# A change to a kernel

A Trainium2 kernel in raw Bass. Each change is traced through the code before it is run; then its result is given, and at the end why.

## The inputs

From the reference program:

~~~python
D_MODEL = 2048
BATCH = 1
SEQ = 512
DEPTH = 1
MIX_WIDTH = D_MODEL
ATTN_WIDTH = MIX_WIDTH // 2
POOL_WIDTH = MIX_WIDTH - ATTN_WIDTH
HEAD_DIM = 64
N_ATTN_HEADS = ATTN_WIDTH // (2 * HEAD_DIM)
ROT_DIM = HEAD_DIM // 4
ROPE_THETA = 500000.0
POOL_WINDOWS = (2, 4, 8, 16)
N_POOL_GROUPS = len(POOL_WINDOWS)
POOL_GROUP = POOL_WIDTH // N_POOL_GROUPS
IN_WIDTH = 4 * ATTN_WIDTH + 2 * POOL_WIDTH
Q_BLOCK = 128
EPS = 1e-6
kernel_name = 'hybrid_diffattn_pool_block'
_drawn_inputs = setup_inputs
def setup_inputs(seed: int = 0) -> dict:
    key = jax.random.key(seed)
    ks = jax.random.split(key, 14)
    nrm = jax.random.normal
    f32 = jnp.float32
    x = nrm(ks[0], (BATCH, SEQ, D_MODEL), f32)
    norm_w = 1.0 + 0.02 * nrm(ks[1], (DEPTH, D_MODEL), f32)
    w_in = nrm(ks[2], (DEPTH, D_MODEL, IN_WIDTH), f32) * D_MODEL ** -0.5
    q_norm_w = 1.0 + 0.02 * nrm(ks[3], (DEPTH, HEAD_DIM), f32)
    k_norm_w = 1.0 + 0.02 * nrm(ks[4], (DEPTH, HEAD_DIM), f32)
    lambda_q1 = 0.1 * nrm(ks[5], (DEPTH, HEAD_DIM), f32)
    lambda_k1 = 0.1 * nrm(ks[6], (DEPTH, HEAD_DIM), f32)
    lambda_q2 = 0.1 * nrm(ks[7], (DEPTH, HEAD_DIM), f32)
    lambda_k2 = 0.1 * nrm(ks[8], (DEPTH, HEAD_DIM), f32)
    subln_w = 1.0 + 0.02 * nrm(ks[9], (DEPTH, 2 * HEAD_DIM), f32)
    w_pool = nrm(ks[10], (DEPTH, N_POOL_GROUPS, POOL_GROUP, POOL_GROUP), f32) * POOL_GROUP ** -0.5
    pool_scale = 1.0 + 0.02 * nrm(ks[11], (DEPTH, POOL_WIDTH), f32)
    w_out = nrm(ks[12], (DEPTH, MIX_WIDTH, D_MODEL), f32) * MIX_WIDTH ** -0.5
    return {'x': x, 'norm_w': norm_w, 'w_in': w_in, 'q_norm_w': q_norm_w, 'k_norm_w': k_norm_w,
            'lambda_q1': lambda_q1, 'lambda_k1': lambda_k1, 'lambda_q2': lambda_q2, 'lambda_k2': lambda_k2,
            'subln_w': subln_w, 'w_pool': w_pool, 'pool_scale': pool_scale, 'w_out': w_out}
def setup_inputs(seed=0):
    import zlib
    import numpy as np
    out = dict(_drawn_inputs(seed))
    spreads = {}
    factors = {'norm_w': 3.41,
     'q_norm_w': 7.305,
     'k_norm_w': 8.0,
     'lambda_q1': 8.0,
     'lambda_q2': 3.2,
     'lambda_k2': 4.922,
     'subln_w': 8.0,
     'pool_scale': 8.0}
    for name, (base, spread) in spreads.items():
        noise = np.random.default_rng([zlib.crc32(name.encode()), seed]).standard_normal(out[name].shape)
        drawn = base * np.exp(spread * noise) if base else spread * noise
        out[name] = __import__('jax').numpy.asarray(drawn.astype(out[name].dtype))
    for name, factor in factors.items():
        out[name] = (out[name] * factor).astype(out[name].dtype)
    return out
~~~

## The kernel

This version passes the check below. Parts that the changes do not touch are left out, as marked.

~~~python
import math
from contextlib import ExitStack
import concourse.bass as bass
from concourse import mybir
F32 = mybir.dt.float32
F32R = mybir.dt.float32r
U8 = mybir.dt.uint8
ALU = mybir.AluOpType
ACT = mybir.ActivationFunctionType
AX_X = mybir.AxisListType.X
P = 128
HEAD_DIM = 64
N_WINDOWS = 4
EPS = 1e-6
LAMBDA_INIT = 0.2
PAD = 8
RAW_SLOTS = 4
W_SLOTS = 4
def hybrid_block(nc, x, x_cols, norm_w, w_in, q_norm_w, k_norm_w, lq1, lk1, lq2, lk2, subln_w, w_pool,
                 pool_scale, w_out, identity, pair_ones, rope_cos, rope_sin, inv_count, out):
    SEQ, D = x.shape
    KT = D // P
    ST = SEQ // P
    A = w_in.shape[1] // 6
    GC = 256
    ROUNDS = A // GC
    UNITS, HALVES = 20, 40
    G_UNITS, G_HALVES = 4, 8
    V_UNITS, V_HALVES = 16, 32
    IN_HALVES = HALVES * (ROUNDS + 1) - G_HALVES
    NC = 512
    KP = KT // 2
    SH = SEQ // 2
    HN = D // 2
    PASSES = 7
    P_HALVES = 2 * KP
    START = 1
    ITEMS = 2 * ST
    SCALE = 1.0 / math.sqrt(HEAD_DIM)
    XW = SEQ + 2 * PAD
    Q, GA, U, GP, K = range(5)
    COLUMNS = (0, 3 * A, 4 * A, 5 * A, A)
    GROUP_BANK = (2, 0, 2, 0, 0)
    V_COLUMN, POOL_BANK = 2 * A, 2
    with ExitStack() as ctx:
        def sb(name, shape, dt=F32):
            return ctx.enter_context(nc.sbuf_tensor(name, shape, dt))
        def sem(name):
            return ctx.enter_context(nc.semaphore(name))
        ARENA = (2 * KT + KT) * SEQ * 4 + RAW_SLOTS * 4096 + 2 * W_SLOTS * 2048 + 3 * 8192 + 2 * 4096 + 2 * 8192 + 21120 + 2 * 2048
        at0 = -(-nc.sbuf_base // 64) * 64
        sb("arena", [P, at0 - nc.sbuf_base + ARENA], U8)
        place = [at0]
        def fixed(name, shape, dt=F32, at=None):
            offset = place[0] if at is None else at
            size = 4
            for n in shape[1:]:
                size *= n
            if at is None:
                place[0] += size
            return nc.alloc_sbuf_tensor_at(name, shape, dt, offset=offset), offset
        h_hi, h_hi_at = fixed("h_hi", [P, KT, SEQ], F32R)
        h_lo, h_lo_at = fixed("h_lo", [P, KT, SEQ], F32R)
        mixed, mixed_at = fixed("mixed", [P, KT * SEQ])
        raw, _ = fixed("raw", [P, RAW_SLOTS, 1024])
        w_hi, _ = fixed("w_hi", [P, W_SLOTS, 512], F32R)
        w_lo, _ = fixed("w_lo", [P, W_SLOTS, 512], F32R)
        q_stack, q_stack_at = fixed("q_stack", [P, 2, 2, SEQ], F32R)
        kh_twice, _ = fixed("kh_twice", [P, 2, 2, SEQ], F32R)
        kl_twice, _ = fixed("kl_twice", [P, 2, 2, SEQ], F32R)
        diff, diff_at = fixed("diff", [P, 2, 2, SEQ], F32R)
        at_hi, at_hi_at = fixed("at_hi", [P, ST, SEQ], F32R)
        at_lo, _ = fixed("at_lo", [P, ST, SEQ], F32R)
        work, work_at = fixed("work", [P, 5 * 2 * XW])
        wp_raw, wp_raw_at = fixed("wp_raw", [P, 512])
        inv_cnt, inv_cnt_at = fixed("inv_cnt", [P, SEQ])
        assert place[0] == at0 + ARENA
        wp_lo, _ = fixed("wp_lo", [P, 512], F32R, at=wp_raw_at)
        wp_hi, _ = fixed("wp_hi", [P, 512], F32R, at=inv_cnt_at)
        wp_hi, wp_lo = wp_hi[:, :], wp_lo[:, :]
        diff_hi, diff_lo = diff[:, 0], diff[:, 1]
        wide_b, _ = fixed("wide_b", [P, KP - RAW_SLOTS, HN], at=at_hi_at)
        tall, _ = fixed("tall", [P, KP, HN], at=q_stack_at)
        corner, _ = fixed("corner", [P, 2, HN], at=work_at)
        form_sum, _ = fixed("form_sum", [P, KP, SH], at=work_at + 8192)
        x_rows, _ = fixed("x_rows", [P, ST, D], at=q_stack_at)
        x_left, _ = fixed("x_left", [P, 2, 2, HN], at=h_hi_at + KP * SEQ * 4)
        x_right, _ = fixed("x_right", [P, 2, 2, HN], at=h_lo_at + KP * SEQ * 4)
        sq_hi, sq_lo = q_stack[:, 0], q_stack[:, 1]
# ... lines 90 to 93 left out
        head_out = sb("head_out", [P, SEQ])
        gate = sb("gate", [P, 2, SEQ])
        rstd_row = sb("rstd_row", [P, SEQ])
        eps_row = sb("eps_row", [P, SEQ])
# ... lines 98 to 123 left out
        ps = ctx.enter_context(nc.psum_tensor("ps", [P, 8, 512], F32))
        S0, TB, OB = 4, 6, 7
        OUT_BANKS = ((0, 1, 2, 3), (S0, S0 + 1, TB, OB))
        PASS_FRESH = (True, True, True, True, False, True, True)
        PASS_WIDE = (False, True, True, False, True, False, True)
        PASS_LANDED = (0, 16, 16, 16, 32, 16, 48)
        x_turned = mixed[:, :].rearrange("p (k n) -> p k n", k=KT)
        mixed_t = mixed[:, :].rearrange("p (k n) -> p k n", k=KT)
        def block_of(row, col, pair):
            return mixed_t[:, col * KP + 2 * pair:col * KP + 2 * pair + 2, row * SH:(row + 1) * SH]
        def sum_of(pair):
            return form_sum[:, 2 * pair:2 * pair + 2, :]
        def form_fp32(p, pair):
            if p == 0 and pair == KP // 2 - 1:
                return wk(2)[:, :, 0:SH]
            return (block_of(0, 1, pair), block_of(0, 0, pair), sum_of(pair), block_of(0, 1, pair),
                    sum_of(pair), block_of(1, 0, pair), block_of(1, 1, pair))[p]
        def form_pair(split, p, pair):
            at = (p % 2) * (KP // 2) + pair
            return split[:, at, :].rearrange("p (j s) -> p j s", j=2)
        def form_tile(split, p, j, i):
            at = (p % 2) * (KP // 2) + j // 2
            return split[:, at, (j % 2) * SH + i * P:(j % 2) * SH + (i + 1) * P]
        def w_tile(p, j):
            if not PASS_WIDE[p]:
                return tall[:, j, :]
            return raw[:, j, :] if j < RAW_SLOTS else wide_b[:, j - RAW_SLOTS, :]
        def x_part(row, col, b):
            return (x_left, x_right)[col][:, row, b % 2, (b // 2) * NC:(b // 2 + 1) * NC]
        def corner_part(b):
            return corner[:, b % 2, (b // 2) * NC:(b // 2 + 1) * NC]
        eps_diag, ones_f32 = probs[:, 0, :], gate[:, 0, 0:P]
        rstd_line = head_out[0:1, :]
        def wk(i):
            return work[:, i * 2 * XW:(i + 1) * 2 * XW].rearrange("p (c n) -> p c n", c=2)[:, :, PAD:PAD + SEQ]
        def wk_cols(i, a, b):
            return work[:, i * 2 * XW:(i + 1) * 2 * XW].rearrange("p (c n) -> p c n", c=2)[:, :, a:b]
        def twice(t):
            return t[:, :].unsqueeze(1).to_broadcast([P, 2, SEQ])
# ... lines 163 to 172 left out
        q_moved = [sem(f"q_moved{h}") for h in range(2)]
        q_low_ready, squares_low_ready = sem("q_low_ready"), sem("squares_low_ready")
        x_squared, x_logged, x_rms_ready = sem("x_squared"), sem("x_logged"), sem("x_rms_ready")
        h_hi_ready, h_lo_ready = sem("h_hi_ready"), sem("h_lo_ready")
        setup_step, lam_summed, lam_exped = sem("setup_step"), sem("lam_summed"), sem("lam_exped")
        raw_in = [sem(f"raw_in{i}") for i in range(RAW_SLOTS)]
        w_hi_ready, w_lo_ready, w_used = sem("w_hi_ready"), sem("w_lo_ready"), sem("w_used")
        wp_in, inv_in, scale_in = sem("wp_in"), sem("inv_in"), sem("scale_in")
        squares_ready, squares_summed, log_ready, rstd_ready = (
            sem("squares_ready"), sem("squares_summed"), sem("log_ready"), sem("rstd_ready"))
        qk_normed, dve_step = sem("qk_normed"), sem("dve_step")
        qk_rotated, qk_hi_ready, k_low_ready = sem("qk_rotated"), sem("qk_hi_ready"), sem("k_low_ready")
        evacuated = sem("evacuated")
        v_hi_ready, v_lo_ready, pool_placed = sem("v_hi_ready"), sem("v_lo_ready"), sem("pool_placed")
        scored, max_ready, exp_done, attn_ready = sem("scored"), sem("max_ready"), sem("exp_done"), sem("attn_ready")
# ... lines 188 to 205 left out
        def w_block(row, col, j):
            return w_out_rows[:, row * KP + j, col * HN:(col + 1) * HN]
        def x_block(tensor, row, col):
            return tensor[:, 2 * row:2 * row + 2, col * HN:(col + 1) * HN]
        def w_ring(u):
            part, jp = divmod(u, KP // 2)
            return w_out_rows[:, KP + 2 * jp:KP + 2 * jp + 2, part * NC:(part + 1) * NC]
        def p_halves(p, j, part):
            return IN_HALVES + P_HALVES * p + (part * KP + j if p == 0 else 2 * j + part) + 1
        def form_count(p, pair):
            return (KP // 2) * p + pair + 1
        def before(m):
            return HALVES - G_HALVES + m
        def v_tile(t, b, part):
            rows = v_all[:, (part * KP + 4 * b) * SEQ:(part * KP + 4 * b + 4) * SEQ].rearrange("p (h n) -> p h n", h=4)
            return rows[:, :, t * P:(t + 1) * P]
        def v_bank(t, b):
            return ps[:, 4 * b + t, :].rearrange("p (h d) -> p h d", h=4)
        def wait_bank(engine, p, b):
            if b % 2 == 0:
                engine.wait_ge(bank_done, 2 * p + b // 2 + 1)
            else:
                engine.wait_ge(w_used, p_halves(p, KP - 1, b // 2))
        block = ctx.enter_context(nc.Block())
        @block.sync
        def _(sp):
            def load_x_cols(n, a, b):
                sp.dma_start(x_turned[:, a:b, :], x_col_tiles[:, a:b, :]).then_inc(x_in[n], 16)
            def load_x_row(t):
                sp.dma_start(x_rows[:, t, :], x_tiles[:, t, :]).then_inc(x_row_in[t], 16)
            def load_v(u):
                b, kp = divmod(u, KP)
                sp.dma_start(raw[:, u % RAW_SLOTS, :].rearrange("p (k n) -> p k n", k=2),
                             w_in_rows[:, 2 * kp:2 * kp + 2, V_COLUMN + b * NC:V_COLUMN + (b + 1) * NC]
                             ).then_inc(raw_in[u % RAW_SLOTS], 16)
            def load_in(g, j, rnd):
                sp.dma_start(raw[:, j, :].rearrange("p (k n) -> p k n", k=4),
                             w_in_rows[:, 4 * j:4 * j + 4, rnd * GC + COLUMNS[g]:rnd * GC + COLUMNS[g] + GC]
                             ).then_inc(raw_in[j], 16)
            def load_ring(u):
                sp.dma_start(raw[:, u % RAW_SLOTS, :].rearrange("p (k n) -> p k n", k=2), w_ring(u)
                             ).then_inc(raw_in[u % RAW_SLOTS], 16)
            def load_wide(j):
                sp.dma_start(w_tile(1, j), w_block(0, 0, j)).then_inc(wide_in[j], 16)
            def load_x(row, col):
                sp.dma_start((x_left, x_right)[col][:, row], x_block(x_tiles, row, col)
                             ).then_inc(x_part_in[2 * row + col], 16)
            def store(row, col):
                sp.dma_start(x_block(out_tiles, row, col), (x_left, x_right)[col][:, row]).then_inc(out_stored, 16)
# ... lines 255 to 281 left out
            def move_k(rnd):
                sp.wait_ge(qk_hi_ready, rnd * 6 + 2)
                sp.dma_start(kh_twice[64:128, 0].bitcast(F32), kh_twice[0:64, 0].bitcast(F32)).then_inc(k_moved, 16)
                sp.dma_start(kh_twice[0:64, 1].bitcast(F32), kh_twice[64:128, 1].bitcast(F32)).then_inc(k_moved, 16)
                sp.wait_ge(k_low_ready, rnd * 2 + 2)
                sp.dma_start(kl_twice[64:128, 0].bitcast(F32), kl_twice[0:64, 0].bitcast(F32)).then_inc(k_moved, 16)
                sp.dma_start(kl_twice[0:64, 1].bitcast(F32), kl_twice[64:128, 1].bitcast(F32)).then_inc(k_moved, 16)
            def move_q(rnd, h):
                sp.wait_ge(q_low_ready, rnd * 4 + 2 * h + 1)
                sp.dma_start(q_stack[64:128, 0, h].bitcast(F32), q_low[0:64, h].bitcast(F32)).then_inc(q_moved[h], 16)
                sp.wait_ge(q_low_ready, rnd * 4 + 2 * h + 2)
                sp.dma_start(q_stack[0:64, 1, h].bitcast(F32), q_low[64:128, h].bitcast(F32)).then_inc(q_moved[h], 16)
            def sp_round(r, last_round=False):
# ... lines 295 to 360 left out
            def add_wide(p, j, row, col):
                pool.wait_ge(w_lo_ready, p_halves(p, j, 1))
                pool.dma_start(w_tile(p, j), w_block(row, col, j), accum_op=ALU.add).then_inc(wide_added[j], 16)
# ... lines 364 to 373 left out
        def _(pe):
# ... lines 375 to 377 left out
            def products(dst, pairs, first, final):
                for i, (lhs, rhs) in enumerate(pairs):
                    last = nc.tensor.matmul(dst, lhs, rhs, start=first and i == 0,
                                            stop=final and i == len(pairs) - 1, skip_group_check=True)
                return last
            def seq_tile(split, k, t):
                return split[:, k, t * P:(t + 1) * P]
            def v_half(v):
# ... lines 386 to 396 left out
                pe.wait_ge(w_lo_ready, v + 1)
                for t in range(ST):
                    last = products(ps[:, 4 * b + t, :], [(seq_tile(h_hi, k, t), w_lo[:, slot, :])], False, k == KT - 1)
                last.then_inc(w_used, 1)
            def in_half(hk, slot, bank, used):
                pe.wait_ge(w_hi_ready, used)
                for kk in range(2):
                    k = 2 * hk + kk
                    for c in range(2):
                        wcol = slice(kk * GC + c * P, kk * GC + (c + 1) * P)
                        products(ps[:, bank + c, :],
                                 [(w_hi[:, slot, wcol], h_hi[:, k, :]), (w_hi[:, slot, wcol], h_lo[:, k, :])],
                                 k == 0, False)
                pe.wait_ge(w_lo_ready, used)
                for kk in range(2):
                    k = 2 * hk + kk
                    for c in range(2):
                        wcol = slice(kk * GC + c * P, kk * GC + (c + 1) * P)
                        last = products(ps[:, bank + c, :], [(w_lo[:, slot, wcol], h_hi[:, k, :])],
                                        False, k == KT - 1)
                last.then_inc(w_used, 1)
            def out_half(h):
                p, hj = divmod(h, P_HALVES)
                part, j = divmod(hj, KP) if p == 0 else divmod(hj, 2)[::-1]
                slot = h % W_SLOTS
                if j % 2 == 0 and (part == 0 or p == 0):
                    pe.wait_ge(form_lo_ready, form_count(p, j // 2))
                pe.wait_ge(w_lo_ready, IN_HALVES + h + 1)
                for i in range(2):
                    b = 2 * part + i
                    bank = OUT_BANKS[p % 2][b]
                    if j == 0 and p >= 2:
                        pe.wait_ge(bank_read, 4 * (p - 2) + b + 1)
                    if j == 0 and p == 3:
                        pe.wait_ge(first_copied, b + 1)
                    hi, lo = form_tile(h_hi, p, j, i), form_tile(h_lo, p, j, i)
                    last = products(ps[:, bank, :],
                                    [(hi, w_hi[:, slot, :]), (lo, w_hi[:, slot, :]), (hi, w_lo[:, slot, :])],
                                    j == 0 and PASS_FRESH[p], j == KP - 1)
                    if j == KP - 1 and i == 0:
                        last.then_inc(bank_done, 1)
                last.then_inc(w_used, 1)
            def pe_round(r, last_round=False):
                for m in range(8, 8 + HALVES):
                    g, hk = divmod(m - 8, G_HALVES)
                    if hk == 0 and g == Q:
                        pe.wait_ge(pool_mixed, r * 2 + START)
                    if hk == 0 and g == GA:
                        pe.wait_ge(qk_normed, r * 3 + 1)
                    if hk == 0 and g == U:
                        pe.wait_ge(qk_normed, r * 3 + 3)
                    if hk == 0 and g == GP:
                        pe.wait_ge(evacuated, r * 3 + 1 + START)
                    if hk == 0 and g == K:
                        pe.wait_ge(evacuated, r * 3 + 3 + START)
                    if last_round and g == K:
                        if hk == 4:
                            pe.wait_ge(pool_mixed, ROUNDS * 2 + START)
                        out_half(2 * hk)
                        out_half(2 * hk + 1)
                    else:
                        in_half(hk, m % W_SLOTS, GROUP_BANK[g], r * HALVES + before(m) + 1)
                    if m in (9, 17):
                        n = int(m == 17)
                        pe.wait_ge(squares_low_ready, r * 4 + n + 1)
                        if n == 0:
                            pe.wait_ge(v_lo_ready, 2 * ST)
                            pe.wait_ge(rstd_ready, r * 4 + START)
                        else:
                            pe.wait_ge(qk_normed, r * 3 + 1)
                        for c in range(2):
                            last = products(ps[:, S0 + c, :], [(ones_pair_r[:, :], sq_hi[:, c, :]),
                                                               (ones_pair_r[:, :], sq_lo[:, c, :])], True, True)
                        last.then_inc(squares_summed, 1)
                    i, odd = divmod(m - 24, 2)
                    if 0 <= i < ITEMS and not odd:
                        h, t = divmod(i, ST)
                        if t == 0:
                            pe.wait_ge(q_moved[h], r * 32 + 32)
                        if i == 0:
                            pe.wait_ge(k_moved, r * 64 + 64)
                            pe.wait_ge(rstd_ready, r * 4 + 2 + START)
                        else:
                            pe.wait_ge(exp_done, r * (2 * ITEMS) + 2 * i)
                        for c in range(2):
                            stacked = q_stack[:, c, h, t * P:(t + 1) * P]
                            last = products(ps[:, S0 + c, :], [(stacked, kh_twice[:, c, h, :]),
                                                               (stacked, kl_twice[:, c, h, :])], True, True)
                        last.then_inc(scored, 1)
                    i, odd = divmod(m - 27, 2)
                    if 0 <= i < ITEMS and not odd:
                        pe.wait_ge(attn_ready, r * ITEMS + i + 1)
                        if i == 0:
                            pe.wait_ge(ident_in, 16)
                        else:
                            pe.wait_ge(at_lo_ready, r * ITEMS + i)
                        for t in range(ST):
# ... lines 494 to 496 left out
                    if m in (35, 43):
                        h = int(m == 43)
                        pe.wait_ge(at_lo_ready, r * ITEMS + ST * (h + 1))
                        pe.wait_ge(head_normed, r * 2 + h + START)
                        for t in range(ST):
                            hi = v_all[:, (2 * r + h) * SEQ + t * P:(2 * r + h) * SEQ + (t + 1) * P]
# ... lines 503 to 513 left out
                    if m == 39:
                        pe.wait_ge(evacuated, r * 3 + 2 + START)
                        pe.wait_ge(diff_lo_ready, r + 1 + START)
                        pe.wait_ge(wp_lo_ready, r + 1 + START)
                        for c in range(2):
                            for k in range(2):
# ... lines 520 to 531 left out
            pe.wait_ge(eps_row_ready, 1)
            for hk in range(G_HALVES):
                in_half(hk, hk % W_SLOTS, GROUP_BANK[K], V_HALVES + hk + 1)
            for r in range(ROUNDS - 1):
                pe_round(r)
            pe_round(ROUNDS - 1, last_round=True)
            pe.wait_ge(rstd_ready, ROUNDS * 4 + START)
            pe.wait_ge(exp_done, ROUNDS * (2 * ITEMS))
            pe.wait_ge(head_normed, ROUNDS * 2 + START)
            for h in range(P_HALVES, PASSES * P_HALVES):
                out_half(h)
        @block.scalar
        def _(act):
            act.dma_start(nw[:, :], norm_w).then_inc(nw_in, 16)
            act.dma_start(ident[:, :], identity).then_inc(ident_in, 16)
            nc.scalar.preload_act_table_set(LN_EXP)
            act.sem_inc(rstd_ready, START)
            act.wait_ge(setup_step, 1)
            def x_high(q):
                act.wait_ge(x_in[q if q < 2 else 1 + q // 2], 16)
                for kk in range(2):
                    k = 2 * q + kk
                    nc.scalar.activation(h_hi[:, k, :], x_turned[:, k, :], ACT.Copy,
                                         scale=nw[:, k:k + 1]).then_inc(h_hi_ready, 1)
            def x_stats(t):
                if t:
                    act.wait_ge(x_squared, t)
                act.wait_ge(x_row_in[t], 16)
                nc.scalar.activation(at_hi[:, :, :].rearrange("p t n -> p (t n)"), x_rows[:, t, :], ACT.Square,
                                     accum_out=x_ss[:, t:t + 1]).then_inc(x_squared, 1)
                if t == ST - 1:
                    act.wait_ge(x_squared, ST)
                    nc.scalar.activation(x_rms[:, :], x_ss[:, :], ACT.Ln, bias=eps_t[:, :],
                                         scale=1.0 / D).then_inc(x_logged, 1)
                    act.wait_ge(x_logged, 1)
                    nc.scalar.activation(x_rms[:, :], x_rms[:, :], ACT.Exp, scale=-0.5).then_inc(x_rms_ready, 1)
            def split_first(n):
                unit, part = divmod(n, 2)
                if part == 0:
                    act.wait_ge(raw_in[unit % RAW_SLOTS], (unit // RAW_SLOTS + 1) * 16)
                if n >= W_SLOTS:
                    act.wait_ge(w_used, n - W_SLOTS + 1)
                nc.scalar.copy(w_hi[:, n % W_SLOTS, :], raw[:, unit % RAW_SLOTS, part * 512:part * 512 + 512]
                               ).then_inc(w_hi_ready, 1)
            def split_high(m, r):
                unit, part = divmod(m, 2)
                if part == 0:
                    act.wait_ge(raw_in[unit % RAW_SLOTS],
                                r * (UNITS // RAW_SLOTS * 16) + (V_UNITS + unit) // RAW_SLOTS * 16 + 16)
                act.wait_ge(w_used, r * HALVES + before(m) - W_SLOTS + 1)
                nc.scalar.copy(w_hi[:, m % W_SLOTS, :], raw[:, unit % RAW_SLOTS, part * 512:part * 512 + 512]
                               ).then_inc(w_hi_ready, 1)
            def v_high(t, b):
                act.wait_ge(x_rstd_ready, 1)
                act.wait_ge(w_used, (b + 1) * KT)
                nc.scalar.activation(v_tile(t, b, 0), v_bank(t, b), ACT.Copy, scale=x_rstd[:, t:t + 1]
                                     ).then_inc(v_hi_ready, 1)
            def log_exp(dst, src, width, bias, count):
                nc.scalar.activation(dst, src, ACT.Ln, bias=bias, scale=1.0 / width).then_inc(log_ready, 1)
                act.wait_ge(log_ready, count)
                nc.scalar.activation(dst, dst, ACT.Exp, scale=-0.5).then_inc(rstd_ready, 1)
            def rstd(dst, src, width, count):
                act.wait_ge(squares_summed, count)
                log_exp(dst, src, width, eps_t[:, :], count)
            def squares(full, high, src):
                nc.scalar.activation(full, src, ACT.Square).then_inc(squares_ready, 1)
                nc.scalar.activation(high, src, ACT.Square).then_inc(squares_ready, 1)
            def form_high(p, pair):
                if p == 0:
                    act.wait_ge(w_used, IN_HALVES - G_HALVES + 2)
                    act.wait_ge(pool_mixed, 2 * pair + 2 + START)
                elif p == 1:
                    act.wait_ge(w_used, IN_HALVES - G_HALVES + 4)
                    act.wait_ge(head_mixed, 2 * pair + 2 + START)
                else:
                    act.wait_ge(w_used, p_halves(p - 2, KP - 1, 1))
# ... lines 608 to 629 left out
            def act_round(r, last_round=False):
                for m in range(8, 8 + HALVES):
                    if m in (8, 16):
                        n = m // 8 - 1
                        act.wait_ge(w_used, r * HALVES + before(m))
                        if n == 0:
                            act.wait_ge(pool_mixed, r * 2 + START)
                        squares(wk(3 * n), sq_hi, ps[:, 2 * n:2 * n + 2, :])
                    if m in (10, 18):
                        n = int(m == 18)
                        act.wait_ge(sums_raised, r * 2 + n + 1)
                        log_exp(wk(3 * n), wk(2), HEAD_DIM, 0.0, r * 4 + n + 1)
                        if n == 0:
                            act.wait_ge(rstd_ready, r * 4 + 1 + START)
                            nc.scalar.activation(wk(1), wk(0), ACT.Square).then_inc(rstd_squared, 1)
                    if m == 17:
                        act.wait_ge(qk_rotated, r * 3 + 1)
                        for c in range(2):
                            rows = slice(64 * c, 64 * c + 64)
                            nc.scalar.copy(kh_twice[rows, c], wk(0)[rows]).then_inc(qk_hi_ready, 1)
                    if m in (19, 21):
                        h = (m - 19) // 2
                        act.wait_ge(qk_rotated, r * 3 + 1 + h + 1)
                        for c in range(2):
                            rows = slice(64 * c, 64 * c + 64)
                            nc.scalar.copy(q_stack[rows, c, h], wk(0)[rows, h]).then_inc(qk_hi_ready, 1)
                    if last_round and m == 41:
                        form_high(0, KP // 2 - 1)
                    if not last_round or m + 3 < 8 + HALVES - G_HALVES:
                        split_high(m + 3, r)
                    else:
                        split_form_w(m - 37 if m < 41 else 2 * m - 78)
                    if m == 10:
                        act.wait_ge(pool_mixed, r * 2 + START)
                        act.dma_start(wp_raw[:, :].rearrange("p (k n) -> p k n", k=2),
                                      w_pool[:, bass.ds(r * 2, 2), :]).then_inc(wp_in, 16)
                        act.dma_start(inv_cnt[:, :], inv_count[bass.ds(r, 1), :].to_broadcast([P, SEQ])
                                      ).then_inc(inv_in, 16)
                        act.dma_start(p_scale[:, :], pool_scale[:, bass.ds(r * 2, 2)]).then_inc(scale_in, 16)
                    i, odd = divmod(m - 26, 2)
                    if 0 <= i <= ITEMS and not odd:
                        if i >= 1:
                            act.wait_ge(at_transposed, r * ITEMS + i)
                            if i - 1 == ST:
                                act.wait_ge(head_done, r * 2 + 1)
                            t = (i - 1) % ST
                            nc.scalar.copy(at_hi[:, :, t * P:(t + 1) * P],
                                           ps[:, TB, :].rearrange("p (t s) -> p t s", t=ST)
                                           ).then_inc(at_hi_ready, 1)
                        if i < ITEMS:
                            act.wait_ge(max_ready, r * ITEMS + i + 1)
                            for c in range(2):
                                nc.scalar.activation(probs[:, c, :], ps[:, S0 + c, :], ACT.Exp,
                                                     bias=neg_max[:, c:c + 1], scale=SCALE,
                                                     accum_out=row_sum[:, c:c + 1]).then_inc(exp_done, 1)
                    if m == 38:
                        act.wait_ge(diff_ready, r + 1)
                        for h in range(2):
                            act.wait_ge(q_moved[h], r * 32 + 32)
                        nc.scalar.copy(diff_hi, wk(4)).then_inc(diff_hi_ready, 1)
                        act.wait_ge(wp_in, r * 16 + 16)
                        nc.scalar.copy(wp_hi, wp_raw[:, :]).then_inc(wp_hi_ready, 1)
                    if last_round and 34 <= m < 37:
                        form_high(0, m - 34)
                    if m == 40:
                        nc.scalar.preload_act_table(ACT.Silu)
                        act.wait_ge(evacuated, r * 3 + 3 + START)
                        nc.scalar.activation(wk(0), wk(0), ACT.Silu).then_inc(pool_gate_ready, 1)
                        nc.scalar.activation(gate[:, :, :], gate[:, :, :], ACT.Silu).then_inc(gate_ready, 1)
                        nc.scalar.preload_act_table_set(LN_EXP)
                    if m in (39, 44):
                        h = int(m == 44)
                        act.wait_ge(head_done, r * 2 + h + 1)
                        act.wait_ge(head_mixed, r * 2 + h + START)
                        act.wait_ge(scored, r * ITEMS + ITEMS)
                        squares(head_out[:, :], hsq_hi, ps[:, OB, :])
                    if last_round and 43 <= m < 46:
                        form_high(1, m - 43)
                    if m == 42:
                        rstd(head_out[:, :], ps[:, S0, :], 2 * HEAD_DIM, r * 4 + 3)
                    if m == 46:
                        rstd(head_out[:, :], ps[:, TB, :], 2 * HEAD_DIM, r * 4 + 4)
                    if last_round and m == 46:
                        act.wait_ge(head_done, ROUNDS * 2)
                        nc.scalar.copy(mixed[:, (KT - 2) * SEQ:].rearrange("p (c n) -> p c n", c=2), wk(2)
                                       ).then_inc(pool_placed, 1)
                    if last_round and m >= 41:
                        split_form_w(2 * m - 77)
            act.wait_ge(nw_in, 16)
            for q in range(2):
                x_high(q)
                split_first(2 * q)
                split_first(2 * q + 1)
            for n in range(1, HALVES):
                if n % 2 and n <= 11:
                    x_high((n + 3) // 2)
                if n == 8:
                    act.wait_ge(lam_summed, 1)
                    nc.scalar.activation(lam_exp[:, :], lam_sum[:, :], ACT.Exp).then_inc(lam_exped, 1)
                split_first(n + 3)
                if 11 <= n <= 14:
                    x_stats(n - 11)
                if KT < n <= KT + ST:
# ... lines 733 to 749 left out
        def _(dve):
            steps = [0]
            def setup(ins):
                steps[0] += 1
                ins.then_inc(setup_step, 1)
                dve.wait_ge(setup_step, steps[0])
            setup(nc.vector.memset(eps_t[:, :], EPS))
            for started in (evacuated, head_normed, head_mixed, pool_mixed, wp_lo_ready, diff_lo_ready):
                dve.sem_inc(started, START)
            def x_low(q):
                for kk in range(2):
                    k = 2 * q + kk
                    dve.wait_ge(h_hi_ready, k + 1)
                    nc.vector.scalar_tensor_tensor(
                        out=h_lo[:, k, :], in0=x_turned[:, k, :], scalar=nw[:, k:k + 1],
                        in1=h_hi[:, k, :].bitcast(F32), op0=ALU.mult, op1=ALU.subtract).then_inc(h_lo_ready, 1)
            def split_rest(slot, src, count):
                dve.wait_ge(w_hi_ready, count)
                nc.vector.tensor_tensor(w_lo[:, slot, :], src, w_hi[:, slot, :].bitcast(F32), ALU.subtract
                                        ).then_inc(w_lo_ready, 1)
            def raw_half(n):
                return raw[:, (n // 2) % RAW_SLOTS, (n % 2) * 512:(n % 2) * 512 + 512]
            def split_low(m, r):
                split_rest(m % W_SLOTS, raw_half(m), r * HALVES + before(m) + 1)
            def split_form_low(h):
                p, hj = divmod(h, P_HALVES)
                src = raw_half(h) if p == 0 else w_tile(p, hj // 2)[:, (hj % 2) * 512:(hj % 2) * 512 + 512]
                split_rest(h % W_SLOTS, src, IN_HALVES + h + 1)
            def v_low(t, b):
                dve.wait_ge(v_hi_ready, b * ST + t + 1)
                nc.vector.scalar_tensor_tensor(out=v_tile(t, b, 1), in0=v_bank(t, b), scalar=x_rstd[:, t:t + 1],
                                               in1=v_tile(t, b, 0).bitcast(F32), op0=ALU.mult, op1=ALU.subtract
                                               ).then_inc(v_lo_ready, 1)
            def scale_evac(to, g):
                bank = GROUP_BANK[g]
                return nc.vector.tensor_tensor(to, ps[:, bank:bank + 2, :], twice(rstd_row), ALU.mult)
            def form_low(p, pair):
                dve.wait_ge(form_hi_ready, form_count(p, pair))
                nc.vector.tensor_tensor(form_pair(h_lo, p, pair), form_fp32(p, pair),
                                        form_pair(h_hi, p, pair).bitcast(F32), ALU.subtract
                                        ).then_inc(form_lo_ready, 1)
            def dve_round(r, last_round=False):
                step = [0]
                def chain(ins):
                    step[0] += 1
                    ins.then_inc(dve_step, 1)
                    dve.wait_ge(dve_step, r * STEPS + step[0])
                def k_low(c):
                    rows = slice(64 * c, 64 * c + 64)
                    dve.wait_ge(qk_hi_ready, r * 6 + c + 1)
                    nc.vector.tensor_tensor(kl_twice[rows, c], wk(0)[rows], kh_twice[rows, c].bitcast(F32),
                                            ALU.subtract).then_inc(k_low_ready, 1)
                def q_low_part(h, c):
                    rows = slice(64 * c, 64 * c + 64)
                    dve.wait_ge(qk_hi_ready, r * 6 + 2 + 2 * h + c + 1)
                    nc.vector.tensor_tensor(q_low[rows, h], wk(0)[rows, h], q_stack[rows, c, h].bitcast(F32),
                                            ALU.subtract).then_inc(q_low_ready, 1)
                def q_turn(h):
                    nc.vector.scalar_tensor_tensor(out=wk(0)[:, h], in0=ps[:, 2 + h, :], scalar=qw[:, :],
                                                   in1=wk(3)[:, h], op0=ALU.mult, op1=ALU.mult
                                                   ).then_inc(qk_normed, 1)
                    dve.wait_ge(qk_normed, r * 3 + 1 + h + 1)
                    nc.vector.tensor_tensor(wk(2)[:, h], wk(0)[:, h], cos_t[:, :], ALU.mult)
                    chain(nc.vector.stream_shuffle(wk(1)[:, h], wk(0)[:, h], ROPE_PARTNER))
                    chain(nc.vector.tensor_tensor(wk(1)[:, h], wk(1)[:, h], sin_t[:, :], ALU.mult))
                    nc.vector.tensor_tensor(wk(0)[:, h], wk(2)[:, h], wk(1)[:, h], ALU.add).then_inc(qk_rotated, 1)
                def mix_pool(to):
                    dve.wait_ge(pool_done, r + 1)
                    dve.wait_ge(scale_in, r * 16 + 16)
                    dve.wait_ge(pool_gate_ready, r + 1)
                    for c in range(2):
                        nc.vector.scalar_tensor_tensor(
                            out=to(c), in0=ps[:, POOL_BANK + c, :], scalar=p_scale[:, c:c + 1], in1=wk(0)[:, c, :],
                            op0=ALU.mult, op1=ALU.mult).then_inc(pool_mixed, 1)
                for m in range(8, 8 + HALVES):
                    if m == 18:
                        k_low(0)
                    if m in (10, 18):
                        n = int(m == 18)
                        dve.wait_ge(squares_summed, r * 4 + n + 1)
                        if n == 1:
                            dve.wait_ge(qk_rotated, r * 3 + 1)
                        nc.vector.tensor_tensor(wk(2), ps[:, S0:S0 + 2, :], twice(eps_row), ALU.add
                                                ).then_inc(sums_raised, 1)
                    if m == 24:
                        dve.wait_ge(w_used, r * HALVES + before(24))
                        scale_evac(gate[:, :, :], GA).then_inc(evacuated, 1)
                    if m == 32:
                        dve.wait_ge(w_used, r * HALVES + before(32))
                        scale_evac(wk(0), U).then_inc(evacuated, 1)
                    if m == 40:
                        dve.wait_ge(w_used, r * HALVES + before(40))
                        scale_evac(wk(0), GP).then_inc(evacuated, 1)
                    if m in (9, 17):
                        n = (m - 9) // 8
                        dve.wait_ge(squares_ready, r * 8 + 2 * n + 2)
                        nc.vector.tensor_tensor(sq_lo, wk(3 * n), sq_hi.bitcast(F32), ALU.subtract
                                                ).then_inc(squares_low_ready, 1)
                    if m == 11:
                        dve.wait_ge(rstd_squared, r + 1)
                        dve.wait_ge(sums_raised, r * 2 + 1)
                        chain(nc.vector.tensor_tensor(wk(1), wk(2), wk(1), ALU.mult))
                        chain(nc.vector.tensor_scalar(wk(1), wk(1), -0.5 / HEAD_DIM, 1.5, ALU.mult, ALU.add))
                    if m == 12:
                        chain(nc.vector.tensor_tensor(wk(0), wk(0), wk(1), ALU.mult))
                        nc.vector.scalar_tensor_tensor(out=wk(0), in0=ps[:, 0:2, :], scalar=kw[:, :], in1=wk(0),
                                                       op0=ALU.mult, op1=ALU.mult).then_inc(qk_normed, 1)
                        dve.wait_ge(qk_normed, r * 3 + 1)
                    if m == 13:
                        nc.vector.tensor_tensor(wk(2), wk(0), twice(cos_t), ALU.mult)
                        chain(nc.vector.stream_shuffle(wk(1), wk(0), ROPE_PARTNER))
                    if m == 15:
                        chain(nc.vector.tensor_tensor(wk(1), wk(1), twice(sin_t), ALU.mult))
                    if m == 16:
                        nc.vector.tensor_tensor(wk(0), wk(2), wk(1), ALU.add).then_inc(qk_rotated, 1)
                    if m == 18:
                        k_low(1)
                        dve.wait_ge(k_low_ready, r * 2 + 2)
                        dve.wait_ge(rstd_ready, r * 4 + 2 + START)
                        q_turn(0)
                    if m == 20:
                        q_turn(1)
                    if m in (19, 22):
                        for c in range(2):
                            q_low_part(int(m == 22), c)
                    i, odd = divmod(m - 25, 2)
                    if 1 <= i <= ITEMS and not odd:
                        dve.wait_ge(exp_done, r * (2 * ITEMS) + 2 * i)
                        chain(nc.vector.reciprocal(row_inv[:, :], row_sum[:, :]))
                        nc.vector.tensor_tensor(coef[:, :], row_inv[:, 1:2], neg_lam[:, :], ALU.mult)
                        chain(nc.vector.tensor_scalar(probs[:, 0, :], probs[:, 0, :], row_inv[:, 0:1], None,
                                                      ALU.mult))
                        nc.vector.scalar_tensor_tensor(out=probs[:, 0, :], in0=probs[:, 1, :],
                                                       scalar=coef[:, :], in1=probs[:, 0, :],
                                                       op0=ALU.mult, op1=ALU.add).then_inc(attn_ready, 1)
                    if last_round and m == 41:
                        mix_pool(lambda c: wk(2)[:, c, :])
                    if not last_round or m + 3 < 8 + HALVES - G_HALVES:
                        split_low(m + 3, r)
                    else:
                        split_form_low(m - 37 if m < 41 else 2 * m - 78)
                    if m in (40, 45):
                        h = int(m == 45)
                        dve.wait_ge(squares_ready, r * 8 + 2 * h + 6)
                        nc.vector.tensor_tensor(hsq_lo, head_out[:, :], hsq_hi.bitcast(F32), ALU.subtract
                                                ).then_inc(squares_low_ready, 1)
                    if 0 <= i < ITEMS and not odd:
                        dve.wait_ge(scored, r * ITEMS + i + 1)
                        chain(nc.vector.reduce_max(row_max[:, :], ps[:, S0:S0 + 2, :], AX_X))
                        nc.vector.tensor_scalar(neg_max[:, :], row_max[:, :], -SCALE, None, ALU.mult
                                                ).then_inc(max_ready, 1)
                    if odd and 1 <= i <= ITEMS:
                        dve.wait_ge(at_hi_ready, r * ITEMS + i)
                        t = (i - 1) % ST
                        nc.vector.tensor_tensor(at_lo[:, :, t * P:(t + 1) * P],
                                                ps[:, TB, :].rearrange("p (t s) -> p t s", t=ST),
                                                at_hi[:, :, t * P:(t + 1) * P].bitcast(F32), ALU.subtract
                                                ).then_inc(at_lo_ready, 1)
                    if m == 33:
                        dve.wait_ge(evacuated, r * 3 + 2 + START)
                        chain(nc.vector.tensor_tensor(wk_cols(1, 1, 527), wk_cols(0, 0, 526), wk_cols(0, 1, 527),
                                                      ALU.add))
                    if m == 35:
                        chain(nc.vector.tensor_tensor(wk_cols(2, 2, 526), wk_cols(1, 1, 525), wk_cols(1, 3, 527),
                                                      ALU.add))
                        chain(nc.vector.tensor_tensor(wk_cols(3, 4, 524), wk_cols(2, 2, 522), wk_cols(2, 6, 526),
                                                      ALU.add))
                    if m == 36:
                        chain(nc.vector.tensor_tensor(wk(4), wk_cols(3, 4, 516), wk_cols(3, 12, 524), ALU.add))
                    if m == 37:
                        dve.wait_ge(inv_in, r * 16 + 16)
                        chosen = work[:, bass.ds(r * (2 * XW) + 2 * XW, 2 * XW)].rearrange(
                            "p (c n) -> p c n", c=2)[:, :, PAD:PAD + SEQ]
                        chain(nc.vector.tensor_tensor(wk(4), chosen, twice(inv_cnt), ALU.mult))
                        nc.vector.tensor_tensor(wk(4), wk(4), wk(0), ALU.subtract).then_inc(diff_ready, 1)
                    if m == 38:
                        dve.wait_ge(diff_hi_ready, r + 1)
                        nc.vector.tensor_tensor(diff_lo, wk(4), diff_hi.bitcast(F32), ALU.subtract
                                                ).then_inc(diff_lo_ready, 1)
                        dve.wait_ge(wp_hi_ready, r + 1)
                        nc.vector.tensor_tensor(wp_lo, wp_raw[:, :], wp_hi.bitcast(F32),
                                                ALU.subtract).then_inc(wp_lo_ready, 1)
                    if last_round and 35 <= m < 38:
                        form_low(0, m - 35)
                    if last_round and m == 41:
                        form_low(0, KP // 2 - 1)
                    if last_round and 44 <= m < 47:
                        form_low(1, m - 44)
                    if not last_round and m == 45:
                        dve.wait_ge(head_done, r * 2 + 2)
                        mix_pool(lambda c: mixed[:, bass.ds(r * (2 * SEQ) + (KP + c) * SEQ, SEQ)])
                    if m in (43, 47):
                        h = int(m == 47)
                        dve.wait_ge(rstd_ready, r * 4 + 3 + h + START)
                        dve.wait_ge(gate_ready, r + 1)
                        nc.vector.scalar_tensor_tensor(out=head_out[:, :], in0=ps[:, OB, :], scalar=sw[:, :],
                                                       in1=head_out[:, :], op0=ALU.mult, op1=ALU.mult
                                                       ).then_inc(head_normed, 1)
                        dve.wait_ge(head_normed, r * 2 + h + 1 + START)
                        nc.vector.tensor_tensor(mixed[:, bass.ds(r * (2 * SEQ) + h * SEQ, SEQ)], head_out[:, :],
                                                gate[:, h, :], ALU.mult).then_inc(head_mixed, 1)
                    if last_round and m >= 41:
                        split_form_low(2 * m - 77)
                assert step[0] == STEPS, step[0]
            dve.wait_ge(nw_in, 16)
            for q in range(2):
                x_low(q)
                for n in (2 * q, 2 * q + 1):
                    split_rest(n, raw_half(n), n + 1)
            for n in range(1, HALVES):
                if n % 2 and n <= 11:
                    x_low((n + 3) // 2)
                if n == 6:
                    setup(nc.vector.memset(wk_cols(0, 0, PAD), 0.0))
                    setup(nc.vector.memset(wk_cols(0, PAD + SEQ, XW), 0.0))
                    dve.wait_ge(lam_loaded, 64)
                    setup(nc.vector.tensor_tensor(lam_prod[:, :, :], lam_in[:, 0:2, :], lam_in[:, 2:4, :], ALU.mult))
                    nc.vector.reduce_sum(lam_sum[:, :], lam_prod[:, :, :], AX_X).then_inc(lam_summed, 1)
                    dve.wait_ge(const_in, CONSTS * 16)
                    setup(nc.vector.tensor_scalar(sw[:, :], sw[:, :], 1.0 - LAMBDA_INIT, None, ALU.mult))
                    setup(nc.vector.tensor_copy(ones_pair_r[:, :], ones_pair[:, :]))
                    setup(nc.vector.memset(ones_all_r[:, :].bitcast(F32), 1.0))
                if n == 10:
# ... lines 973 to 1005 left out
            def form_sum_of(to, left, right):
                nc.vector.tensor_tensor(to, left, right, ALU.subtract).then_inc(form_summed, 1)
# ... lines 1008 to 1040 left out
            def add_corner(row, col, b, op):
                to = x_part(row, col, b)
                nc.vector.tensor_tensor(to, to, corner_part(b), op).then_inc(x_summed, 1)
            form_low(1, KP // 2 - 1)
            for h in range(18, PASSES * P_HALVES):
# ... lines 1046 to 1049 left out
                if p == 1 and hj in (2, 5, 8, 11):
                    pair = (hj - 2) // 3
                    if pair == 0:
                        dve.wait_ge(head_mixed, ROUNDS * 2 + START)
                        dve.wait_ge(pool_placed, 1)
                    form_sum_of(sum_of(pair), block_of(1, 0, pair), block_of(1, 1, pair))
# ... lines 1056 to 1086 left out
CONSTS = 8
LN_EXP = "natural_log_exp_and_others"
WARM = 16
STEPS = 38
ROPE_PARTNER = list(range(8, 16)) + list(range(0, 8)) + list(range(16, 32))
def kernel(x, norm_w, w_in, q_norm_w, k_norm_w, lambda_q1, lambda_k1, lambda_q2, lambda_k2, subln_w,
# ... lines 1093 to 1124 left out
    args = [nc.dram_tensor(f"in_{n}", a.shape, mybir.dt.from_np(a.dtype), kind="ExternalInput").ap()
            for n, a in arrays.items()]
    out = nc.dram_tensor("out", (seq, d), F32, kind="ExternalOutput").ap()
# ... lines 1128 to 1131 left out
~~~

## The check

Each version is built for the chip and then run in the instruction-level simulator with its race detector on. The run must end, and the outputs must be finite and agree with the reference within bounds. A version can fail by a data race, a semaphore race, a deadlock, NaN or inf, wrong values, a read of memory that it has not written, or a refusal by the build. The simulator fills memory that was never written with NaN and refuses most reads of bytes that still belong to an earlier tile.

## Change 1, to the kernel above

~~~diff
--- before.py
+++ after.py
@@ -38,8 +38,8 @@
     ITEMS = 2 * ST
     SCALE = 1.0 / math.sqrt(HEAD_DIM)
     XW = SEQ + 2 * PAD
-    Q, GA, U, GP, K = range(5)
-    COLUMNS = (0, 3 * A, 4 * A, 5 * A, A)
+    Q, U, GA, GP, K = range(5)
+    COLUMNS = (0, 4 * A, 3 * A, 5 * A, A)
     GROUP_BANK = (2, 0, 2, 0, 0)
     V_COLUMN, POOL_BANK = 2 * A, 2
     with ExitStack() as ctx:
@@ -441,9 +441,9 @@
                     g, hk = divmod(m - 8, G_HALVES)
                     if hk == 0 and g == Q:
                         pe.wait_ge(pool_mixed, r * 2 + START)
+                    if hk == 0 and g == U:
+                        pe.wait_ge(qk_normed, r * 3 + 1)
                     if hk == 0 and g == GA:
-                        pe.wait_ge(qk_normed, r * 3 + 1)
-                    if hk == 0 and g == U:
                         pe.wait_ge(qk_normed, r * 3 + 3)
                     if hk == 0 and g == GP:
                         pe.wait_ge(evacuated, r * 3 + 1 + START)
@@ -682,7 +682,7 @@
                                 nc.scalar.activation(probs[:, c, :], ps[:, S0 + c, :], ACT.Exp,
                                                      bias=neg_max[:, c:c + 1], scale=SCALE,
                                                      accum_out=row_sum[:, c:c + 1]).then_inc(exp_done, 1)
-                    if m == 38:
+                    if m == 35:
                         act.wait_ge(diff_ready, r + 1)
                         for h in range(2):
                             act.wait_ge(q_moved[h], r * 32 + 32)
@@ -833,10 +833,10 @@
                                                 ).then_inc(sums_raised, 1)
                     if m == 24:
                         dve.wait_ge(w_used, r * HALVES + before(24))
-                        scale_evac(gate[:, :, :], GA).then_inc(evacuated, 1)
+                        scale_evac(wk(0), U).then_inc(evacuated, 1)
                     if m == 32:
                         dve.wait_ge(w_used, r * HALVES + before(32))
-                        scale_evac(wk(0), U).then_inc(evacuated, 1)
+                        scale_evac(gate[:, :, :], GA).then_inc(evacuated, 1)
                     if m == 40:
                         dve.wait_ge(w_used, r * HALVES + before(40))
                         scale_evac(wk(0), GP).then_inc(evacuated, 1)
@@ -905,24 +905,25 @@
                                                 ps[:, TB, :].rearrange("p (t s) -> p t s", t=ST),
                                                 at_hi[:, :, t * P:(t + 1) * P].bitcast(F32), ALU.subtract
                                                 ).then_inc(at_lo_ready, 1)
-                    if m == 33:
-                        dve.wait_ge(evacuated, r * 3 + 2 + START)
+                    if m == 26:
+                        dve.wait_ge(evacuated, r * 3 + 1 + START)
                         chain(nc.vector.tensor_tensor(wk_cols(1, 1, 527), wk_cols(0, 0, 526), wk_cols(0, 1, 527),
                                                       ALU.add))
-                    if m == 35:
+                    if m == 28:
                         chain(nc.vector.tensor_tensor(wk_cols(2, 2, 526), wk_cols(1, 1, 525), wk_cols(1, 3, 527),
                                                       ALU.add))
+                    if m == 30:
                         chain(nc.vector.tensor_tensor(wk_cols(3, 4, 524), wk_cols(2, 2, 522), wk_cols(2, 6, 526),
                                                       ALU.add))
-                    if m == 36:
+                    if m == 32:
                         chain(nc.vector.tensor_tensor(wk(4), wk_cols(3, 4, 516), wk_cols(3, 12, 524), ALU.add))
-                    if m == 37:
+                    if m == 34:
                         dve.wait_ge(inv_in, r * 16 + 16)
                         chosen = work[:, bass.ds(r * (2 * XW) + 2 * XW, 2 * XW)].rearrange(
                             "p (c n) -> p c n", c=2)[:, :, PAD:PAD + SEQ]
                         chain(nc.vector.tensor_tensor(wk(4), chosen, twice(inv_cnt), ALU.mult))
                         nc.vector.tensor_tensor(wk(4), wk(4), wk(0), ALU.subtract).then_inc(diff_ready, 1)
-                    if m == 38:
+                    if m == 36:
                         dve.wait_ge(diff_hi_ready, r + 1)
                         nc.vector.tensor_tensor(diff_lo, wk(4), diff_hi.bitcast(F32), ALU.subtract
                                                 ).then_inc(diff_lo_ready, 1)
~~~

### Trace

1. The hunks, in order.
- Indices: `Q, U, GA, GP, K = range(5)`, with `COLUMNS` entries 1 and 2 swapped. `GROUP_BANK` stays `(2, 0, 2, 0, 0)`.
- PE gates: U at m=16 waits `qk_normed` r*3+1. GA at m=24 waits r*3+3.
- ACT: the diff_hi/wp_hi block moves from m=38 to m=35 (`diff`, `wp_hi`, `diff_ready`, `q_moved`, `wp_in`).
- DVE evacuation: U goes into `wk(0)` at m=24, GA into `gate` at m=32 (banks 0-3, `evacuated`).
- DVE pool sums: from 33/35/35/36/37 to 26/28/30/32/34 (`wk(0)` to `wk(4)`, `inv_cnt`, `diff_ready`). The diff_lo/wp_lo block goes from m=38 to m=36.

2. Columns and banks. U is index 1: column 4A, bank 0. GA is index 2: column 3A, bank 2. `scale_evac` reads `GROUP_BANK[g]`, so at m=24 it reads banks 0-1, which PE filled at m=16..23, and at m=32 banks 2-3, filled at m=24..31. `load_in` takes `COLUMNS[g]`; its caller in sp_round is left out. The printed names agree.

3. PE gates on PSUM. U overwrites banks 0-1 after `qk_normed` r*3+1, the increment of the K product reading `ps[:, 0:2, :]` at m=12. GA overwrites banks 2-3 after r*3+3, the increment of `q_turn(1)`, the last reader of `ps[:, 2 + h, :]`. GP at m=32 overwrites banks 0-1 after `evacuated` r*3+1+START, which is now the U evacuation. The pool product at m=39 writes banks 2-3 after r*3+2+START, now the GA evacuation. K at m=40 waits for the third. For r=0 these are 2, 3 and 4, as DVE starts the semaphore at 1. Each bank is free when rewritten.

4. Does `wk(0)` at m=24 destroy rotated Q data? Its readers are the ACT copies at m=19 and 21 and the `q_low_part` calls at m=19 and 22. The last call waits `qk_hi_ready` up to r*6+6, so all ACT copies are complete. K's ACT copies were counted at r*6+2. No cross-engine reader is left.

5. What remains is DVE against itself: `q_low_part(1, c)` at m=22 reads `wk(0)[rows, 1]`, and m=24 writes all of `wk(0)`. Do any waits cover it? At m=22 and 23, `split_low` waits on `w_hi_ready`, which does not depend on q_low. At m=24 the wait is `w_used` r*40+56, meaning PE finished half 23, whose low split DVE issued at m=20. No `chain` lies between; the first is at m=25. So no semaphore proves those reads complete. In the old placement at m=32, the chains from m=25 on did.

6. Is that write-after-read ordered anyway? The Trainium skill's TensorE page calls ACT and DVE strict FIFO, and its VectorE page says the next op does not start until the pipe empties after the previous one. The same page warns that this does not make a same-engine read-after-write safe, and that an op not held may start earlier. The pair here is the other direction: an old read, then a new write, with two or more DVE splits between them. In a FIFO streaming engine the read's inputs are consumed before a later op's results emerge. A caution remains: the passing code puts `dve.wait_ge(k_low_ready, r * 2 + 2)` before `q_turn(0)` overwrites `wk(0)`, the same kind of pair. A detector that demands a semaphore would report m=24. This stays as a residual risk.

7. RAW into the sums. m=26 waits `evacuated` r*3+1+START, exactly the m=24 evacuation. The read `wk_cols(0, 0, 526)` includes columns 0..7, and `wk_cols(0, 1, 527)` the right pad 520..526; both were set by the two memsets. Each following sum is chained: wk(1) to wk(2) to wk(3) to wk(4). The chain count is still 1+1+1+1+1 for these blocks, so `STEPS` = 38 is unchanged.

8. Are wk(1)..wk(4) free that early? wk(1) and wk(2) were last read by `q_turn(1)`'s final add at m=20, whose `qk_rotated` feeds ACT and returns as `qk_hi_ready` at m=22. wk(3) was last read by the q_turn products, counted by `qk_normed`. ACT's read of wk(2) at m=18 is counted by `rstd_ready`. The previous round's ACT read of wk(4) ended before `diff_hi_ready`. No printed ACT write reaches these buffers between m=26 and m=36. At m=34 `chosen` is wk(1+r), from wk(1) for r=0 to wk(4) for r=3, all intact. wk(0) still holds U at m=34, since GP arrives only at m=40. That write also follows `diff_hi_ready`, itself after `diff_ready`.

9. The alias. `wp_hi` lies at `inv_cnt_at`. ACT's write at m=35 follows `diff_ready` r+1, incremented after the chained read of `inv_cnt` at m=34. `wp_lo` overwrites `wp_raw` at m=36 after `wp_hi_ready`, so ACT's read is over. The waits on `inv_in` and `wp_in` name DMAs issued at ACT m=10. The q_low allocation is left out; the `q_moved` waits moved together with the diff_hi write.

10. Deadlock, middle trip. ACT m=35 needs DVE m=34. DVE m=34 needs `w_hi_ready` for half 37 (ACT m=34) and `at_hi_ready` r*8+4 (ACT m=34, i=4). ACT m=34 needs transposition 4 (PE m=33) and `max_ready` r*8+5 (DVE m=33), which needs score 4 (PE m=32). PE m=32 needs the m=24 evacuation. DVE m=36 needs ACT m=36 for i=5. That ACT step waits `head_done` r*2+1, from PE m=35, which needs `at_lo_ready` r*8+4 from DVE m=34. Every edge points backward. The pool product's own waits at PE m=39 need DVE m=32 and m=36 only. `form_low(0, 0)` at DVE m=35 pairs with `form_high` at ACT m=34, whose printed waits for p=0 do not involve the diff block; the rest of form_high is left out.

11. `gate`. GA now lands at m=32. The previous readers, the m=43/47 products, are long chained over. ACT's Silu at m=40 waits `evacuated` r*3+3+START, covering both GA and GP. The readers at m=43 wait `gate_ready`. All operands keep their engines and dtypes, and no space grows.

12. Weighing. Bank, column and semaphore relabelling are consistent, aliases stay guarded and no cycle appears. The riskiest new access is the `wk(0)` write at m=24: ACT's reads are closed by the `qk_hi_ready` wait in `q_low_part`, while DVE's own reads rest on queue order alone. The forecast is a pass, with a data race at that pair as the main alternative.

Verdict before the run: it passes the check (chance of passing: 72 in 100).

### Result

The version failed with a data race.

~~~text
RaceCondition: Single-core race (core 0)
WRITE(work_61) without proper synchronization with prior op READ(work_61) which is DVE instruction #129, but this WRITE is only synchronized with DVE instructions through #127.
Prior Instruction I-6158 : DVE TensorTensor wait:S[qk_hi_ready]>=R[DVE_tmp_6155] out=[dt.float32r@q_low_73_set+512:[[1024, 64], [1, 512]]] in=[dt.float32@work_61_set+536:[[5280, 64], [1, 512]], dt.float32@q_stack_55_set+512:[[2048, 64], [1, 512]]] op=AluOpType.subtract  update:S[q_low_ready]++1
Current Instruction I-6172 : DVE TensorTensor wait:S[w_used]>=R[DVE_tmp_6147] out=[dt.float32@work_61_set+8:[[5280, 128], [528, 2], [1, 512]]] in=[dt.float32@ps_set:[[4096, 128], [1, 1024]], dt.float32@rstd_row_set:[[512, 128], [0, 2], [1, 512]]] op=AluOpType.mult  update:S[evacuated]++1
~~~

## Trying a fix

Steps 5 and 6 found this pair. DVE #129 is `q_low_part(1, 0)`; I-6172 is the U evacuation, synchronized only through #127. The second read, `q_low_part(1, 1)`, is equally exposed. DVE must wait for `q_low_ready` r*4+4 before writing `wk(0)`, which covers both.

~~~diff
--- before.py
+++ after.py
@@ -834,4 +834,5 @@
                     if m == 24:
                         dve.wait_ge(w_used, r * HALVES + before(24))
+                        dve.wait_ge(q_low_ready, r * 4 + 4)
                         scale_evac(wk(0), U).then_inc(evacuated, 1)
                     if m == 32:
~~~

Four `q_low_part` calls per round raise `q_low_ready`, the last at m=22, so r*4+4 covers both m=22 reads and DVE has already issued what the wait needs. No count or `STEPS` changes. The GP write at m=40 is guarded through `diff_hi_ready`, and the early sums follow finished readers. The remaining risk is an order in the left-out parts of the SP, PE or form code that this race hid; a pass is much likelier. Chance of passing: 90 in 100.

The patched version passed the check.

The run confirms that a DVE wait on `q_low_ready` before the U evacuation ends the race, with no second fault behind it; the patched version was not run on a chip. The patch cures the fault and keeps every line of the change. It gives up only the overlap of that write with DVE's own unfinished `q_low_part` reads at m=22. The try says that DVE must wait for `q_low_ready`; that is one way. A wait that covers a later DVE instruction also covers the reads, as the chains from m=25 on did for the write at m=32.

## Why change 1 failed

The rule behind the message: a DVE write over bytes that an earlier DVE instruction read needs a wait that reaches that read, or an explicit drain. Before the change, the chains from m=25 on stood between the reads and the write at m=32, and m=24 wrote `gate`.

Harm on a chip is unclear: the Trainium skill's TensorE page calls the DVE queue strict FIFO, and the stale results on its VectorE page are of a read after a write.

The trace in hindsight. Step 5 reached the exact pair and the correct finding. Step 6 then set against it an argument from FIFO issue and streaming order, which the check does not accept. It left the pair as a residual risk, although it also wrote that a detector demanding a semaphore "would report m=24". The passing code pointed to the answer in a line which step 6 itself cited. `dve.wait_ge(k_low_ready, r * 2 + 2)` stands before `q_turn(0)`, which overwrites `wk(0)` after DVE's own `k_low` reads. The new m=24 write had no such wait on `q_low_ready` until the patched version gave it one.

Step 4's "No cross-engine reader is left" holds, but it covered only ACT's copies. Step 8 names the previous round's ACT read of wk(4) but not DVE's own last read of it, for `diff_lo` at m=36; many chains follow that read. Step 12 named the right access as riskiest and still forecast a pass at 72.

To carry over. When a DVE write to a buffer is moved or added, check that a wait or an explicit drain between it and DVE's own last reads of that buffer covers those reads, a wait through their own increments or that of a later DVE instruction, since this race detector does not accept DVE queue order for an overwrite after a read.
